# A change to a kernel

A Trainium2 kernel in Tile. Each change is traced through the code before it is run; then its result is given, and at the end why.

## The inputs

From the reference program:

~~~python
D_MODEL = 1024
BATCH = 1
SEQ = 256
DEPTH = 1
N_HEADS = 8
HEAD_DIM = 128
ATTN_WIDTH = N_HEADS * HEAD_DIM
ROPE_THETA = 10000.0
IDX_HEADS = 8
IDX_DIM = 64
IDX_TOPK_MAX = 256
Q_BLOCK = 32
SGU_GROUPS = 8
SGU_WIDTH = 1024
SGU_GROUP_DIM = SGU_WIDTH // SGU_GROUPS
CHUNK = 128
N_GROUPS = 4
EXPERTS_PER_GROUP = 8
N_EXPERTS = N_GROUPS * EXPERTS_PER_GROUP
TOP_K_INNER = 2
D_EXPERT = 256
NORM_EPS = 1e-6
SPLIT_SIZES = (ATTN_WIDTH, ATTN_WIDTH, ATTN_WIDTH,
               IDX_HEADS * IDX_DIM, IDX_DIM, IDX_HEADS,
               SGU_WIDTH, SGU_WIDTH,
               D_MODEL, D_MODEL)
D_IN_PROJ = sum(SPLIT_SIZES)
HEAD_DIM_2 = 64
A_HEADS = 4
B_HEADS = 4
C_HEADS = 8
C_KV_HEADS = 2
A_W = A_HEADS * HEAD_DIM_2
B_W = B_HEADS * HEAD_DIM_2
C_QW = C_HEADS * HEAD_DIM_2
C_KVW = C_KV_HEADS * HEAD_DIM_2
N_BRANCH = 3
IN_SIZES = (A_W, A_W, A_W, B_W, B_W, B_W, B_HEADS, C_QW, C_KVW, C_KVW, D_MODEL, D_MODEL, D_MODEL)
IN_COLS = sum(IN_SIZES)
MOBA_BLOCK = 256
def setup_inputs(seed=0):
    out = dict(first_inputs(seed))
    for name, value in second_inputs(seed + 1).items():
        if name != "x":
            out[name + "_2"] = value
    return out
def setup_inputs(seed=0):
    import zlib
    import numpy as np
    out = dict(_drawn_inputs(seed))
    spreads = {}
    factors = {'sgu_norm_g': 2.796,
     'b_router_group': 4.862,
     'b_router_expert': 3.831,
     'ln1_2': 2.712,
     'sinks_2': 5.041,
     'conv_b_2': 3.824,
     'ln2_2': 3.273}
    for name, (base, spread) in spreads.items():
        noise = np.random.default_rng([zlib.crc32(name.encode()), seed]).standard_normal(out[name].shape)
        drawn = base * np.exp(spread * noise) if base else spread * noise
        out[name] = __import__('jax').numpy.asarray(drawn.astype(out[name].dtype))
    for name, factor in factors.items():
        out[name] = (out[name] * factor).astype(out[name].dtype)
    return out
~~~

## The kernel

This version passes the check below. Parts that the changes do not touch are left out, as marked.

~~~python
import math
from contextlib import ExitStack, contextmanager
from collections import deque
import numpy as np
import concourse.bass as bass
import concourse.tile as tile
from concourse import mybir
from concourse.masks import make_identity
F32 = mybir.dt.float32
F32R = mybir.dt.float32r
BF16 = mybir.dt.bfloat16
I32 = mybir.dt.int32
U32 = mybir.dt.uint32
AF = mybir.ActivationFunctionType
OP = mybir.AluOpType
AX = mybir.AxisListType
P = 128
S = 256
NT = 2
D = 1024
KD = 8
EPS = 1e-6
BIG = 1e30
MAGIC = 12582912.0
SLOTS_A = 10
# ... lines 26 to 33 stand in the diff
        self.ntake = 0
        self.live = {}
    def add(self, dram, n, count, first=0, width=1):
        for i in range(first, first + count):
            self.items.append((dram[i], n, width))
    def add_slots(self, tile, count, width=1, last=None, first=0):
        for w in range(first, first + count):
            self.free.append((tile, w, width, last))
        self.pump()
# ... lines 43 to 56 left out
    def pump(self):
        while self.nload < len(self.items):
            src, n, width = self.items[self.nload]
            found = self.slot_for(width)
            if found is None:
                return
            t = found[0].rearrange("p a b -> p (a b)")
# ... lines 64 to 69 stand in the diff
        i = self.ntake
        self.ntake += 1
        return self.live[i][0], i
    def done(self, i):
        self.free += self.live.pop(i)[1]
        self.pump()
# ... lines 76 to 80 left out
def _build(ctx, tc, nc, a, out):
    consts = ctx.enter_context(tc.tile_pool(name="consts", bufs=1))
    psum = ctx.enter_context(tc.tile_pool(name="psum", bufs=1, space=bass.MemoryType.PSUM))
    dram = ctx.enter_context(tc.tile_pool(name="dram", bufs=1, space=bass.MemoryType.DRAM))
    big = ctx.enter_context(tc.tile_pool(name="big", bufs=1))
    def mm(shape, name="mm"):
        return psum.tile(shape, F32, name=name, tag="mm", bufs=4)
    def sm(shape, name="sm"):
        return psum.tile(shape, F32, name=name, tag="sm", bufs=4)
    def blk(n, shape, name, dt=F32):
        return big.tile(shape, dt, name=name, tag=f"B{n}", bufs=1)
    def parts(n, shape, name):
        t = blk(n, [shape[0], 2, *shape[1:]], name, F32R)
# ... lines 94 to 104 stand in the diff
    moe0 = len(ring.items)
    ring.add(a["u_exp"], 2048, 94, width=2)
    ring.add(a["u_c0"], 1024, 2)
    ring.add(a["u_exp"], 2048, 2, 94, width=2)
    moe1 = len(ring.items)
# ... lines 110 to 116 left out
    turn = [0]
    def split(wt, n):
        w = turn[0] % 3
        turn[0] += 1
        ww = big.tile([P, 2, UNIT], F32R, name="ww", tag=f"w{w}", bufs=1)
        wh, wl = ww[:, 0, :], ww[:, 1, :]
        step = n if turn[0] > 2 else n // 2
        for c in range(0, n, step):
# ... lines 125 to 130 stand in the diff
        ring.done(i)
        return ww
    def dense_a(xh, xl, pss, k0, nk, kt, c0, n, stride):
        order = [(kk, t) for kk in range(nk) for t in range(NT)]
        if k0 + nk == kt:
            order = [(kk, t) for t in range(NT) for kk in range(nk)]
        mat_a(xh, xl, pss, weights(nk * stride), order, k0, kt, c0, n, stride)
    def mat_a(xh, xl, pss, ww, order, k0, kt, c0, n, stride):
        wh, wl = ww
        for kk, t in order:
            k = k0 + kk
            rh = wh[:, kk * stride + c0:kk * stride + c0 + n]
            rl = wl[:, kk * stride + c0:kk * stride + c0 + n]
            lh = xh[:, k, t * P:(t + 1) * P]
            ll = xl[:, k, t * P:(t + 1) * P]
# ... lines 146 to 148 left out
    def mat_b(ps, xx, wh, wl, c, k, kt, first=True):
        nc.tensor.matmul(ps, wh[:, c:c + P], xx[:, 0, k, :], start=(k == 0 and first), stop=False, skip_group_check=True)
        nc.tensor.matmul(ps, wh[:, c:c + P], xx[:, 1, k, :], start=False, stop=False, skip_group_check=True)
        nc.tensor.matmul(ps, wl[:, c:c + P], xx[:, 0, k, :], start=False, stop=(k == kt - 1), skip_group_check=True)
    def chunk_b(xx, kt=KD):
        pss = [mm([P, 2, S]) for _ in range(2)]
        return pss, [lambda u=u: unit_b(pss, xx, u, weights(1024), kt) for u in range(kt // 2)]
    def unit_b(pss, xx, u, ww, kt=KD, half=None):
        order = [(kk, b) for kk in range(2) if half in (None, kk) for b in range(4)]
        if 2 * u + 2 == kt:
            order = [(kk, b) for b2 in range(2) for kk in range(2) for b in (2 * b2, 2 * b2 + 1)]
        for kk, b in order:
            mat_b(pss[b // 2][:, b % 2, :], xx, *ww, kk * 512 + b * P, 2 * u + kk, kt, b % 2 == 0)
    def run_b(xx, kt=KD):
        pss, todo = chunk_b(xx, kt)
# ... lines 164 to 166 left out
    def run_a(xh, xl, kt=KD):
        pss = [mm([P, 512]) for _ in range(NT)]
        for u in range(kt // 2):
            dense_a(xh, xl, pss, 2 * u, 2, kt, 0, 512, 512)
# ... lines 171 to 177 left out
    def times_row(dst, ps, r):
        nc.vector.tensor_tensor(dst, ps, r[:, None, :].to_broadcast([P, 2, S]), op=OP.mult)
    def hilo(hi, lo, src):
        nc.scalar.activation(hi, src, AF.Copy)
        nc.vector.tensor_tensor(lo, src, hi.bitcast(F32), op=OP.subtract)
    def evac_scaled(dst, ps, sc, eng):
        if eng:
            nc.vector.tensor_scalar(dst, ps, sc, None, op0=OP.mult)
        else:
            nc.scalar.activation(dst, ps, AF.Copy, scale=sc)
    def rms_scale(dst, ss):
        n = ss.shape[-1]
        ms = consts.tile([P, n], F32, name="ms", tag=f"ms{n}", bufs=2)
        nc.vector.tensor_scalar(ms, ss, 1.0 / D, EPS, op0=OP.mult, op1=OP.add)
        nc.gpsimd.tensor_tensor(dst, ms, mhalf[:, :n], op=OP.pow)
    h = big.tile([P, NT, D], F32, name="h", tag="h", bufs=1)
    p3s = ExitStack()
    p3 = p3s.enter_context(tc.tile_pool(name="p3", bufs=1, side="right"))
# ... lines 196 to 199 left out
    warm = blk(7, [P, P], "warm", BF16)
    nc.vector.memset(warm, 1.0)
    onec = consts.tile([P, 1], F32, name="onec")
    nc.vector.memset(onec, 1.0)
    table = consts.tile([P, 1], F32, name="table")
    nc.scalar.activation(table, onec, AF.Copy)
    pp = consts.tile([P, a["pp"].shape[1]], F32, name="pp")
    nc.scalar.dma_start(pp, a["pp"])
# ... lines 208 to 216 stand in the diff
    def ppv(name):
        o, n = PPO[name]
        return pp[:, o:o + n]
    def row(name):
        o, n = RO[name]
# ... lines 222 to 230 stand in the diff
    nc.vector.memset(mhalf, -0.5)
    halfpi = consts.tile([P, 1], F32, name="halfpi")
    nc.vector.memset(halfpi, math.pi / 2)
    def keep_warm(n, junk=None):
        w = warm if junk is None else ident.bitcast(BF16)[:, 0:P]
        if junk is None:
            junk = sm([P, P], name="junk")
        for _ in range(n):
            nc.tensor.matmul(junk, w, w, start=True, stop=True)
# ... lines 240 to 251 stand in the diff
        t1 = p3.tile([P, 512], F32, name="rt1", tag="rt1", bufs=2)
        t2 = p3.tile([P, 512], F32, name="rt2", tag="rt2", bufs=2)
        w = n * d
        cv = cost[:, t, ::st]
        sv = sin2[:, t, :, ::st]
        nc.vector.tensor_tensor(t1[:, :w].rearrange("p (g d) -> p g d", d=half),
                                ps.rearrange("p (g d) -> p g d", d=half),
                                cv[:, None, :].to_broadcast([P, 2 * n, half]), op=OP.mult)
        p4 = ps.rearrange("p (h two d) -> p h two d", two=2, d=half)
        o4 = t2[:, :w].rearrange("p (h two d) -> p h two d", two=2, d=half)
        for j in range(2):
            nc.vector.tensor_tensor(o4[:, :, j, :], p4[:, :, 1 - j, :],
                                    sv[:, j, :][:, None, :].to_broadcast([P, n, half]), op=OP.mult)
        nc.vector.tensor_tensor(dst, t1[:, :w], t2[:, :w], op=OP.add)
        if dst2 is not None:
            nc.vector.tensor_tensor(dst2, t1[:, :w], t2[:, :w], op=OP.add)
    qiT = p3.tile([P, 4, S], F32, name="qiT")
    kiT = p3.tile([P, S], F32, name="kiT")
    wi = p3.tile([P, NT, 8], F32, name="wi")
    def proj_chunk():
        pss = [mm([P, 512]) for _ in range(NT)]
        for u in range(4):
            dense_a(xh, xl, pss, 2 * u, 2, KD, 0, 512, 512)
        return pss
    def transpose_into(dst, src, n, eng):
        pt = sm([P, 4, P])
        for j in range(n):
            nc.tensor.transpose(pt[:, j, :], src[:, j * P:(j + 1) * P], ident)
        if eng == "a":
# ... lines 281 to 327 stand in the diff
    bias = [p3.tile([P, P * (t + 1)], F32, name=f"bias{t}") for t in range(NT)]
    def keep(t):
        nk = P * (t + 1)
        per = 512 // nk
        acc = p3.tile([P, S], F32, name="acc", tag="acc", bufs=1)
        for h0 in range(0, 8, per):
# ... lines 334 to 336 left out
            for j, hh in enumerate(hs):
                b0 = 64 * (hh % 2)
                nc.tensor.matmul(pscore[:, j, :], qiT[b0:b0 + 64, hh // 2, t * P:(t + 1) * P],
                                 kiT[b0:b0 + 64, :nk], start=True, stop=True)
            rel = p3.tile([P, 512], F32, name="rel", tag="rel", bufs=2)
            nc.scalar.activation(rel, pscore.rearrange("p a b -> p (a b)"), AF.Relu)
            for j, hh in enumerate(hs):
                rv = rel[:, j * nk:(j + 1) * nk]
                if hh == 0:
                    nc.vector.tensor_scalar(acc[:, :nk], rv, wi[:, t, 0:1], None, op0=OP.mult)
                else:
                    nc.vector.scalar_tensor_tensor(acc[:, :nk], rv, wi[:, t, hh:hh + 1], acc[:, :nk],
                                                   op0=OP.mult, op1=OP.add)
        wk = [p3.tile([P, S], F32, name=f"wk{i}", tag=f"wk{i}", bufs=1) for i in range(2)]
        nc.gpsimd.affine_select(out=wk[0][:, :nk], in_=acc[:, :nk], pattern=[[-1, nk]], compare_op=OP.is_ge,
                                fill=-BIG, base=t * P, channel_multiplier=1)
        for r in range(8):
            m8 = p3.tile([P, 8], F32, name="m8", tag="m8", bufs=2)
            nc.vector.max(out=m8, in_=wk[r % 2][:, :nk])
            nc.vector.match_replace(out=wk[(r + 1) % 2][:, :nk], in_to_replace=m8, in_values=wk[r % 2][:, :nk],
                                    imm_value=-2 * BIG)
        nc.vector.tensor_scalar(wk[1][:, :nk], wk[0][:, :nk], -1.5 * BIG, BIG, op0=OP.is_lt, op1=OP.mult)
# ... lines 359 to 376 stand in the diff
            nc.vector.tensor_scalar(wi[:, t, :], pkw[:, t, 64:72], rs1[:, t:t + 1], None, op0=OP.mult)
            transpose_into(kiT[:, None, t * P:(t + 1) * P], kr, 1, "a")
    def qk_rope(dst, c, pss):
        for t in range(NT):
            qr = p3.tile([P, 512], F32, name="qr", tag="qr", bufs=2)
            rope(qr, pss[t], 4, 128, t)
            transpose_into(dst[:, 4 * c:4 * c + 4, t * P:(t + 1) * P], qr, 4, "a")
# ... lines 384 to 398 stand in the diff
        if name == "v":
            late = lambda c=c, pss=pss: v_out(c, pss)
        else:
            late = lambda dst={"q": qT, "k": kT}[name], c=c, pss=pss: qk_rope(dst, c, pss)
    late()
    t5s = blk(8, [32, 2, 512], "t5s")
# ... lines 405 to 407 left out
    tb = consts.tile([32, 12], F32, name="tb")
# ... lines 409 to 416 left out
    def softmax_t(pool, ps, bias_ap, nk, scale, init, sink=None):
        lg = pool.tile([P, S], F32, name="lg", tag="lg", bufs=3)
        st = pool.tile([P, 4], F32, name="st", tag="st", bufs=6)
        nc.vector.tensor_tensor_reduce(lg[:, :nk], ps, bias_ap, -scale, init, OP.add, OP.min, st[:, 0:1])
        pr = pool.tile([P, S], F32, name="pr", tag="pr", bufs=3)
        nc.scalar.activation(pr[:, :nk], lg[:, :nk], AF.Exp, bias=st[:, 0:1], scale=-1.0, accum_out=st[:, 1:2])
        if sink is not None:
            nc.scalar.activation(st[:, 2:3], sink, AF.Exp, bias=st[:, 0:1])
# ... lines 425 to 429 left out
    sv = blk(7, [P, NT, D], "sv")
    todo = []
    for c in range(2):
        pss = [mm([P, 512]) for _ in range(NT)]
        def unit(u, c=c, pss=pss):
            dense_a(xh, xl, pss, 2 * u, 2, KD, 0, 512, 512)
            if u == 3:
                for t in range(NT):
                    evac_scaled(sv[:, t, c * 512:(c + 1) * 512], pss[t], rs1[:, t:t + 1], t)
        todo += [lambda u=u, f=unit: f(u) for u in range(4)]
    groups = [(t, hp) for t in range(NT) for hp in range(0, 8, 2)]
    def scores(t, hp):
        nk = P * (t + 1)
        prs = []
        for hh in (hp, hp + 1):
            pl = sm([P, nk])
            nc.tensor.matmul(pl, qT[:, hh, t * P:(t + 1) * P], kT[:, hh, :nk], start=True, stop=True)
            prs.append(softmax_t(p3, pl, bias[t], nk, 128 ** -0.5, FMAX))
        return prs
    prs = scores(*groups[0])
    for i, (t, hp) in enumerate(groups):
# ... lines 451 to 456 left out
        pT = p3.tile([P, 4, P], F32, name="pT", tag="pT", bufs=2)
        nc.scalar.activation(pT[:, :n, :], pt[:, :n, :], AF.Copy)
# ... lines 459 to 472 left out
    ringb = bs.enter_context(tc.tile_pool(name="ringb", bufs=1, side="right"))
    ring.add_slots(ringb.tile([P, 8, UNIT], F32, name="r"), 4, 2, moe1)
# ... lines 475 to 479 left out
    for t in range(NT):
        nc.vector.tensor_scalar(dg1[:, t * P:(t + 1) * P], ident, rs1[:, t:t + 1], None, op0=OP.mult)
# ... lines 482 to 484 left out
    nc.scalar.activation(rb1, prb, AF.Copy)
    su = blk(8, [P, 8, S], "su")
    for c in range(2):
        pss = run_b(xx)
# ... lines 489 to 494 left out
    ws = blk(0, [P, 2, D], "ws")
# ... lines 496 to 536 left out
        pss = run_a(ysh, ysl)
# ... lines 538 to 540 left out
    ringd = bs.enter_context(tc.tile_pool(name="ringd", bufs=1, side="right"))
    ring.add_slots(ringd.tile([P, 6, UNIT], F32, name="r"), 3, 2, moe1)
    for n, count, early in ((0, 1, 6), (7, 1, 26), (8, 1, 26), (34, 2, 6)):
        ring_blk(n, count, moe1 - early)
    _, mTh, mTl = parts(12, [P, 8, S], "mT")
    for c in range(2):
        pss = run_a(yTh, yTl)
# ... lines 548 to 555 left out
    ringc = ms_.enter_context(tc.tile_pool(name="ringc", bufs=1))
    ring.add_slots(ringc.tile([P, 2, UNIT], F32, name="rc"), 1, 2, moe1)
# ... lines 558 to 584 left out
    def add_to_h(c, t, c0=0, n=512):
# ... lines 586 to 628 left out
        for _ in range(n):
            q.popleft()()
    def ranked(t, i, by, cm_, first=False, last=False):
# ... lines 632 to 642 left out
    with tc.manual_schedule(engines={mybir.EngineType.PE}):
        pss = [mm([P, 512]) for _ in range(NT)]
# ... lines 645 to 651 left out
        pss = [mm([P, 512]) for _ in range(NT)]
# ... lines 653 to 663 left out
        ww = [weights(1024) for _ in range(2)]
        old_w = [(turn[0] + x) % 3 for x in range(3)]
        def give(x):
            ring.add_slots(big.tile([P, 2, UNIT], F32, name="rw", tag=f"w{old_w[x]}", bufs=1), 1, 2, moe1 - 10)
        give(0)
        mat_a(mTh, mTl, pss, ww[0], [(kk, 0) for kk in range(2)], 4, KD, 0, 512, 512)
        for t in range(NT):
            router(0, t)
        mat_a(mTh, mTl, pss, ww[1], [(kk, 0) for kk in range(2)], 6, KD, 0, 512, 512)
    with tc.manual_schedule(engines={mybir.EngineType.PE, mybir.EngineType.DVE, mybir.EngineType.Activation}):
        add_to_h(1, 0)
        squares(1, 0)
        mat_a(mTh, mTl, pss, ww[0], [(kk, 1) for kk in range(2)], 4, KD, 0, 512, 512)
# ... lines 677 to 682 left out
        mat_a(mTh, mTl, pss, ww[1], [(kk, 1) for kk in range(2)], 6, KD, 0, 512, 512)
# ... lines 684 to 702 left out
        acc = [[mm([P, 512], name="acc") for _ in range(NT)] for _ in range(2)]
        acc = [[acc[hf][t] for hf in range(2)] for t in range(NT)]
        sums_from_h(0, 0)
        for _ in range(5):
            steps(r1, 1)
            steps(r0, 1)
        ranked(0, 0, oneb, code, first=True)
        ranked(0, 0, upper, cm[:, 0, :], last=True)
        sums_from_h(0, 1)
        for _ in range(4):
            steps(r1, 1)
            steps(r0, 1)
        ranked(1, 0, oneb, code, first=True)
# ... lines 716 to 780 left out
        nc.scalar.activation(yh, py, AF.Copy, scale=gs)
        nc.vector.scalar_tensor_tensor(yl, py, gs, yh.bitcast(F32), op0=OP.mult, op1=OP.subtract)
# ... lines 783 to 790 left out
    def beyond():
# ... lines 792 to 794 left out
        with tc.If(most > 32):
# ... lines 796 to 801 left out
            with tc.For_i(0, nw, 1):
                nc.vector.tensor_scalar(cgw, cgw, 32.0, None, op0=OP.subtract)
                for e in range(32):
# ... lines 805 to 824 left out
                    for hf in range(2):
                        nc.gpsimd.dma_start(w, unit_of(24 * q + 16 + 4 * hf + j))
# ... lines 827 to 829 left out
                        scatter(hf, G, gated_rows(py, gs, 32), False)
    gg = consts.tile([P, KD], F32, name="gg")
    nc.vector.tensor_tensor(gg, ppv("gf"), ppv("ln1"), op=OP.mult)
    def choose(q):
        if q:
            cgp = m3.tile([P, 2, NT], F32, name="cgp", tag="cgp", bufs=2)
            nc.vector.tensor_scalar(cgp, cg, 1024.0 * q, None, op0=OP.subtract)
            onehot(e0, sT, slot, cgp)
    def products_in(q, junk):
        ph = sm([P, 512])
        for u in range(4):
# ... lines 841 to 844 left out
            us = [ring.take() for _ in range(2)]
# ... lines 846 to 851 left out
            for _, i in us:
                ring.done(i)
# ... lines 854 to 856 left out
    def products_out(at):
        us = [ring.take() for _ in range(2)]
        py = sm([P, 512])
        for kk in range(2):
# ... lines 861 to 864 left out
        for _, i in us:
            ring.done(i)
        return py
    def gf_rows():
        gfd = blk(8, [P, KD + 1, P], "gfd")
        one2 = gfd[:, KD, :]
        nc.vector.memset(one2, 1.0)
        gfrow = blk(7, [P, KD, P], "gfrow")
        for k in range(0, KD, 4):
# ... lines 874 to 877 left out
            nc.scalar.activation(gfrow[:, k:k + 4, :], pb, AF.Copy)
# ... lines 879 to 897 left out
    with tc.manual_schedule(engines={mybir.EngineType.PE}):
        for q in range(7):
# ... lines 900 to 903 left out
            at, G, gs, gf = group(q)
            pys = [products_out(at) for _ in range(2)]
            for hf in range(2):
                scatter(hf, G, gated_rows(pys[hf], gs, P), False)
        one2, gfrow = gf
# ... lines 909 to 921 stand in the diff
        for i, (w, x) in enumerate(((wh, 0), (wl, 0), (wh, 1))):
            for b in bs:
                c = kk * 512 + b * P
                nc.tensor.matmul(pss[b // 2][:, b % 2, :], w[:, c:c + P], xx[:, x, k, :], start=(k == 0 and b % 2 == 0 and i == 0),
                                 stop=(k == kt - 1 and i == 2), skip_group_check=True)
# ... lines 927 to 934 left out
    def high(k, pt):
        nc.scalar.activation(uu[:, 0, k, :], pt, AF.Copy, scale=gg[:, k:k + 1])
    def low(k, pt):
        nc.vector.scalar_tensor_tensor(uu[:, 1, k, :], pt, gg[:, k:k + 1], uu[:, 0, k, :].bitcast(F32),
                                       op0=OP.mult, op1=OP.subtract)
    def scatter_part(hf, c, n):
        for i, y in enumerate(ys):
            for t in range(NT):
                nc.tensor.matmul(acc[t][hf][:, c:c + n], G[:, t * P:(t + 1) * P], y[:, c:c + n], start=False, stop=(i == 1),
                                 skip_group_check=True)
    def rows_part(py, c, n):
        nc.scalar.activation(ys[0][:, c:c + n], py, AF.Copy, scale=gs)
        nc.vector.scalar_tensor_tensor(ys[1][:, c:c + n], py, gs, ys[0][:, c:c + n].bitcast(F32), op0=OP.mult, op1=OP.subtract)
    def sums_part(hf, c, n):
        for t in range(NT):
            hv = h[:, t, hf * 512 + c:hf * 512 + c + n]
            if t:
                nc.scalar.activation(hv, acc[t][hf][:, c:c + n], AF.Copy)
            else:
                nc.vector.tensor_copy(hv, acc[t][hf][:, c:c + n])
    def split_next():
        wt, i = ring.take()
        ww, wh, wl = halves(wt)
        return ww, wh, wl, i
    with tc.manual_schedule(engines={mybir.EngineType.PE, mybir.EngineType.DVE, mybir.EngineType.Activation}):
        us = [ring.take() for _ in range(2)]
        py = [sm([P, 256]) for _ in range(2)]
        for i, (w, _) in enumerate(us):
# ... lines 963 to 968 left out
        for _, i in us:
            ring.done(i)
        ys = [m3.tile([P, 512], F32R, name=n, tag=n, bufs=1) for n in ("yh", "yl")]
        uu, uh, ul = parts(12, [P, KD, S], "uu")
        w0, wh0, wl0, i0 = split_next()
        w1, wh1, wl1, i1 = split_next()
# ... lines 975 to 988 left out
        ring.done(i0)
        low(1, pts[1])
        psa = [sm([P, 2, S], name="psa") for _ in range(2)]
        unit_by_parts(psa, uu, 0, w0, 0)
# ... lines 993 to 996 left out
        unit_by_parts(psa, uu, 0, w0, 1)
# ... lines 998 to 1000 left out
        ring.done(i1)
        us = [ring.take() for _ in range(2)]
        assert ring.ntake == moe1
        w2, wh2, wl2, i2 = split_next()
# ... lines 1005 to 1007 left out
        ring.done(i2)
        py = mm([P, 512])
        for kk in range(2):
# ... lines 1011 to 1014 left out
        for _, i in us:
            ring.done(i)
        rows_part(py, 0, 512)
        unit_by_parts(psa, uu, 1, w1, 0)
        w3, wh3, wl3, i3 = split_next()
# ... lines 1020 to 1024 left out
        unit_by_parts(psa, uu, 1, w1, 1, (0, 1))
        wl3(512)
        ring.done(i3)
        pts = turn_k((4, 5, 6, 7), mm)
        unit_by_parts(psa, uu, 1, w1, 1, (2, 3))
# ... lines 1030 to 1036 left out
        ring.done(i4)
        x2 = h
        ssd = consts.tile([P, 2 * NT], F32, name="ssd")
        scr4 = blk(34, [P, 2 * NT, D], "scr")
        for t in range(NT):
            nc.scalar.activation(scr4[:, t, :], h[:, t, :], AF.Square, accum_out=ssd[:, t:t + 1])
            nc.vector.tensor_tensor(x2[:, t, :], h[:, t, :], gfrow, op=OP.mult)
# ... lines 1044 to 1047 left out
        ring.done(i5)
        for t in range(NT):
            nc.scalar.activation(scr4[:, NT + t, :], x2[:, t, :], AF.Square, accum_out=ssd[:, NT + t:NT + t + 1])
        ra = consts.tile([P, 3, NT], F32, name="ra")
        rms_scale(ra[:, 0, :], ssd[:, 0:NT])
        nc.vector.tensor_tensor(ssd[:, NT:], ssd[:, NT:], ra[:, 0, :], op=OP.mult)
        nc.vector.tensor_tensor(ssd[:, NT:], ssd[:, NT:], ra[:, 0, :], op=OP.mult)
        rms_scale(ra[:, 1, :], ssd[:, NT:])
        nc.vector.tensor_tensor(ra[:, 2, :], ra[:, 0, :], ra[:, 1, :], op=OP.mult)
        rr = ra[:, 2, :]
        for kk in range(2):
            unit_by_parts(psa, uu, 2, w2, kk)
        for kk in range(2):
            unit_by_parts(psa, uu, 3, w3, kk)
# ... lines 1062 to 1072 left out
    for t in range(NT):
        nc.vector.tensor_scalar(x2[:, t, :], x2[:, t, :], ra[:, 0, t:t + 1], None, op0=OP.mult)
# ... lines 1075 to 1077 left out
    def evac_b(dst, ps, r, back=False):
        nc.vector.tensor_tensor(dst[:, :, ::-1] if back else dst, ps, r[:, None, :].to_broadcast([P, 2, S]), op=OP.mult)
    qk = blk(0, [P, 4, 2, S], "qk")
    qa, ka, qb, kb = (qk[:, i] for i in range(4))
    qcv = blk(56, [P, 2, 4, S], "qcv")
# ... lines 1083 to 1085 left out
    pss = [mm([P, 512]) for _ in range(NT)]
    for k0, w in ((0, w4), (2, w5)):
        mat_a(uh, ul, pss, w, [(kk, t) for kk in range(2) for t in range(NT)], k0, KD, 0, 512, 512)
    prb = mm([P, S])
# ... lines 1090 to 1092 left out
    nc.scalar.activation(rb, prb, AF.Copy)
    nc.scalar.activation(rbq, prb, AF.Copy, scale=0.125)
# ... lines 1095 to 1097 left out
    tb8 = blk(8, [P, 8, S], "tb8")
    for dst, h0, n in ((tb4, 0, 4), (tb8, 4, 8)):
        nc.sync.dma_start(dst, bass.AP(tensor=drow.tensor, offset=drow.offset + h0 * 512,
                                         ap=[[1, P], [512, n], [1, S]]))
    def vab_unit(u):
        dense_a(uh, ul, pss, 2 * u, 2, KD, 0, 512, 512)
        if u == 3:
# ... lines 1105 to 1113 stand in the diff
        def scores(i):
            t, sl = groups[i]
            nk = P * (t + 1)
            prs = []
            for e in range(2):
# ... lines 1119 to 1129 left out
                else:
                    pr = softmax_t(d1, pl, b, nk, 1.0, nsink[:, hh:hh + 1], sink=sinks[:, hh:hh + 1])
                prs.append(pr)
            probs[i] = prs
        def turned(i):
# ... lines 1135 to 1141 left out
            nc.scalar.activation(pTs[i][:, :n, :], pt[:, :n, :], AF.Copy)
# ... lines 1143 to 1157 left out
    pkv = [mm([P, 260]) for _ in range(NT)]
    def key_unit(u):
        dense_a(uh, ul, pkv, 2 * u, 2, KD, 0, 260, 260)
    with tc.manual_schedule(engines={mybir.EngineType.PE}):
# ... lines 1162 to 1180 left out
        for t in range(NT):
            nc.scalar.activation(vc[:, t, :], pkv[t][:, 128:256], AF.Copy, scale=rr[:, t:t + 1])
            nc.vector.scalar_tensor_tensor(fz[:, t, :], pkv[t][:, 256:260], rr[:, t:t + 1], row("bf"), op0=OP.mult, op1=OP.add)
# ... lines 1184 to 1204 left out
        for o in (0, 64):
            nc.vector.tensor_tensor(lw[:, :, o:o + 4], lm, po, op=OP.subtract)
            nc.vector.tensor_tensor(lw[:, :, o + 32:o + 36], po, lm, op=OP.subtract)
# ... lines 1208 to 1298 left out
    _, mh2, ml2 = parts(12, [P, 8, S], "m2T")
# ... lines 1300 to 1309 left out
    e1 = e1s.enter_context(tc.tile_pool(name="e1", bufs=1, side="right"))
    lnf = e1.tile([P, D], F32, name="lnf")
# ... lines 1312 to 1318 left out
    for c in range(2):
        pss = [mm([P, 512]) for _ in range(NT)]
        for u in range(4):
            dense_a(mh2, ml2, pss, 2 * u, 2, KD, 0, 512, 512)
        for t in range(NT):
            xv = x2[:, t, c * 512:(c + 1) * 512]
            nc.vector.tensor_tensor(xv, pss[t], xv, op=OP.add)
        for k in range(4 * c, 4 * c + 4):
# ... lines 1327 to 1332 left out
            nc.vector.scalar_tensor_tensor(zl[:, k, :], pt, ln2[:, k:k + 1], zh[:, k, :].bitcast(F32),
                                           op0=OP.mult, op1=OP.subtract)
        for t in range(NT):
            junk = e1.tile([P, 512], F32, name="junk", tag="sa", bufs=2)
            nc.scalar.activation(junk, x2[:, t, c * 512:(c + 1) * 512], AF.Square, accum_out=ss3[:, t, c:c + 1])
    d2s.close()
    rs3 = consts.tile([P, NT], F32, name="rs3")
    nc.vector.tensor_tensor(ss[:, :NT], ss3[:, :, 0], ss3[:, :, 1], op=OP.add)
    rms_scale(rs3, ss[:, :NT])
# ... lines 1342 to 1345 left out
    def row_of_scales():
        prb = mm([P, S])
        nc.tensor.matmul(prb, one3, dg3, start=True, stop=True)
        nc.scalar.activation(rb3, prb, AF.Copy)
    cw = cwb[:, :132].rearrange("p (j b c) -> p j b c", b=4, c=3)
    cb = cwb[:, 132:].rearrange("p (j b) -> p j b", b=4)
    NJ = 11
    def up(j):
        wide = j < NJ - 2
        pu = [sm([P, 2, S]) for _ in range(4 if wide else 2)]
        for u in range(4):
            wh, wl = weights(1024)
            for kk in range(2):
                k = 2 * u + kk
                for b in range(4):
                    c = kk * 512 + b * P
                    if wide:
                        nc.tensor.matmul(pu[b], wh[:, c:c + P], zz[:, :, k, :], start=(k == 0), stop=False, skip_group_check=True)
                        nc.tensor.matmul(pu[b][:, 0, :], wl[:, c:c + P], zz[:, 0, k, :], start=False, stop=(k == KD - 1), skip_group_check=True)
                    else:
                        mat_b(pu[b // 2][:, b % 2, :], zz, wh, wl, c, k, KD, b % 2 == 0)
# ... lines 1367 to 1369 left out
        for b in range(4):
            xv = xs[b // 2][:, b % 2, :]
            nc.scalar.activation(xv, pu[b][:, 1, :], AF.Copy)
            nc.vector.tensor_tensor(xv, pu[b][:, 0, :], xv, op=OP.add)
        return xs
    def gated(j, pu):
        yv = [e1.tile([P, 2, S], F32, name=f"cy{i}", tag=f"cy{i}", bufs=2) for i in range(2)]
        xs = pu if j < NJ - 2 else [e1.tile([P, 2, S], F32, name=f"cx{i}", tag=f"cx{i}", bufs=2) for i in range(2)]
        for i in range(2):
            nc.vector.tensor_tensor(xs[i], pu[i], rb3[:, None, :].to_broadcast([P, 2, S]), op=OP.mult)
        for b in range(4):
            src = xs[b // 2][:, b % 2, :]
            yb = yv[b // 2][:, b % 2, :]
            nc.scalar.activation(yb, src, AF.Identity, scale=cw[:, j, b, 2:3], bias=cb[:, j, b:b + 1])
# ... lines 1384 to 1392 left out
    def down(j, act):
        ah, al = act
        ws = []
        for hf in range(2):
            wt, i = ring.take()
            ws.append(split(wt, 1024))
            ring.done(i)
        order = [(t, hf) for t in range(NT) for hf in range(2)] if j == NJ - 1 else \
            [(t, hf) for hf in range(2) for t in range(NT)]
        for t, hf in order:
            wh, wl = ws[hf]
            for c0, c1 in ((0, 256), (256, 512)) if j == NJ - 1 and t * hf else ((0, 512),):
                ac = acc[t][hf][:, c0:c1]
                for kk in range(2):
                    lh = ah[:, kk, t * P:(t + 1) * P]
                    rh = wh[:, kk * 512 + c0:kk * 512 + c1]
                    nc.tensor.matmul(ac, lh, rh, start=(j == 0 and kk == 0), stop=False, skip_group_check=True)
                    nc.tensor.matmul(ac, lh, wl[:, kk * 512 + c0:kk * 512 + c1], start=False, stop=False,
# ... lines 1411 to 1415 left out
    acc = [[mm([P, 512], name="acc") for _ in range(2)] for _ in range(NT)]
# ... lines 1417 to 1426 left out
    down(NJ - 2, act[NJ - 2])
    down(NJ - 1, act[NJ - 1])
    assert ring.ntake == len(ring.items)
    rs4 = consts.tile([P, NT], F32, name="rs4")
# ... lines 1431 to 1459 stand in the diff
    u = w.reshape(K // (kper * P), kper, P, N // ncols, ncols).transpose(3, 0, 2, 1, 4)
    return np.ascontiguousarray(u.reshape(-1, P, kper * ncols))
def _cols(v, n=None):
    return v.reshape(-1, P).T
def _bucket():
# ... lines 1465 to 1467 left out
    large = me + (np.log(f / np.float32(me)) / np.float32(math.log(4096 / me)) * np.float32(16)).astype(np.int32)
    return np.where(d < me, d, np.minimum(large, 31))
def layout(i):
# ... lines 1471 to 1473 left out
    o["x"] = x.reshape(NT, P, D)
    o["xT"] = np.ascontiguousarray(x.T.reshape(KD, P, S).transpose(1, 0, 2))
# ... lines 1476 to 1482 left out
    o["u_in"] = np.concatenate([_units(m) for m in (q, k, v, sv, su, ga, gb)])
# ... lines 1484 to 1488 left out
    u = np.concatenate([ein, eout], axis=1).reshape(96, 2, P, 1024)
    o["u_exp"] = np.ascontiguousarray(u.transpose(0, 2, 1, 3)).reshape(96, P, 2048)
    w = f["w_in_2"][0]
    qc = w[:, 1540:2052].reshape(D, 2, 4, 64).transpose(0, 2, 1, 3).reshape(D, 512)
    vab = np.concatenate([w[:, 512:768], w[:, 1280:1536]], axis=1)
    o["u_c0"] = np.concatenate([_units(w[:, 0:512]), _units(vab), _units(w[:, 768:1280])])
    c3 = np.concatenate([w[:, 2052:2180], w[:, 2180:2308], w[:, 1536:1540]], axis=1)
    o["u_c3"] = _units(c3, 260)
    o["u_c4"] = np.concatenate([_units(qc), _units(w[:, 2308:5380])])
    wpc = f["w_pc_2"][0].reshape(2, 4, 64, D).transpose(1, 0, 2, 3).reshape(512, D)
    pa, pb, pc = (_units(w_).reshape(2, -1, P, 1024) for w_ in (f["w_pa_2"][0], f["w_pb_2"][0], wpc))
    o["u_p"] = np.concatenate([pa, pb, pc], axis=1).reshape(8, P, 1024)
    o["u_wo"] = _units(f["w_o_2"][0])
    up = f["w_up_2"][0].reshape(D, 2, 11, 256).transpose(0, 2, 1, 3).reshape(D, 5632)
# ... lines 1503 to 1518 left out
    parts = dict(g1=_cols(f["norm1_g"][0]), sgu_g=_cols(f["sgu_norm_g"][0]), g2=_cols(f["norm2_g"][0]),
                 gf=_cols(f["norm_f_g"]), ln1=_cols(f["ln1_2"][0]), ln2=_cols(f["ln2_2"][0]))
    o["sel"] = sel.astype(fl)
    o["cwb"] = np.ascontiguousarray(np.concatenate([cw, cb], axis=1))
    o["pp"] = np.ascontiguousarray(np.concatenate(list(parts.values()), axis=1))
# ... lines 1524 to 1527 left out
    inv = np.power(fl(10000.0), -np.arange(0, 128, 2, dtype=fl) / fl(128))
    slot = (np.arange(4)[:, None] * 256 + np.arange(32)[None, :]).reshape(-1)
    rparts = dict(inv=inv.astype(fl), iota=np.arange(32, dtype=fl), slot=slot.astype(fl),
                  br=np.concatenate([f["b_router_expert"][0], f["b_router_group"][0]]),
                  bf=f["b_f_2"][0], sinks=f["sinks_2"][0])
# ... lines 1533 to 1538 left out
    o["sgu_b"] = f["sgu_b"][0].reshape(1, D)
    o["gf"] = f["norm_f_g"][None, :]
    o["lnf"] = f["ln_f_2"][None, :]
    wr = np.concatenate([f["w_router_expert"][0], f["w_router_group"][0]], axis=1)
# ... lines 1543 to 1567 left out
~~~

## The check

Each version is built for the chip and then run in the instruction-level simulator with its race detector on. The run must end, and the outputs must be finite and agree with the reference within bounds. A version can fail by a data race, a semaphore race, a deadlock, NaN or inf, wrong values, a read of memory that it has not written, or a refusal by the build. The simulator fills memory that was never written with NaN and refuses most reads of bytes that still belong to an earlier tile. Tile gives a tile its slot at its first write; tiles of one tag take their slots in the order in which the code first writes them, while other ready work may be reordered; a deadlock over slots is found when the kernel is built.

## Change 1, to the kernel above

~~~diff
--- before.py
+++ after.py
@@ -26,8 +26,9 @@
 SLOTS_B = 10
 UNIT = 1024
 class Ring:
-    def __init__(self, nc):
+    def __init__(self, nc, between):
         self.nc = nc
+        self.between = between
         self.items = []
         self.free = []
         self.nload = 0
@@ -64,6 +65,8 @@
             step = n if self.nload else n // 2
             for c in range(0, n, step):
                 self.nc.sync.dma_start(t[:, c:c + step], src[:, c:c + step])
+                if c + step < n:
+                    self.between()
             self.live[self.nload] = (t, found[1])
             self.nload += 1
     def take(self):
@@ -94,11 +97,11 @@
         return t, t[:, 0], t[:, 1]
     def ring_blk(n, count, last=None):
         ring.add_slots(blk(n, [P, 2 * count, UNIT], "r"), count, 2, last)
-    ring = Ring(nc)
+    ring = Ring(nc, lambda: nc.sync.dma_start(xn[:, 1, :], a["xT"][:, 1, :]))
     ring.add(a["u_in0"], 1024, 4)
-    ring.add(a["u_in"], 1024, 4)
+    ring.add(a["u_in"], 1024, 3)
     ring.add(a["u_kw"], 576, 1)
-    ring.add(a["u_in"], 1024, 52, 4)
+    ring.add(a["u_in"], 1024, 53, 3)
     ring.add(a["u_wa"], 1024, 8)
     ring.add(a["u_wb"], 1024, 8)
     ring.add(a["u_wout"], 1024, 8)
@@ -125,6 +128,13 @@
             nc.scalar.activation(wh[:, c:c + step], wt[:, c:c + step], AF.Copy)
             nc.vector.tensor_tensor(wl[:, c:c + step], wt[:, c:c + step], wh[:, c:c + step].bitcast(F32), op=OP.subtract)
         return wh, wl
+    def halves(wt, n=512):
+        w = turn[0] % 3
+        turn[0] += 1
+        ww = big.tile([P, 2, UNIT], F32R, name="ww", tag=f"w{w}", bufs=1)
+        wh, wl = ww[:, 0, :], ww[:, 1, :]
+        return (wh, wl), lambda c: nc.scalar.activation(wh[:, c:c + n], wt[:, c:c + n], AF.Copy), \
+            lambda c: nc.vector.tensor_tensor(wl[:, c:c + n], wt[:, c:c + n], wh[:, c:c + n].bitcast(F32), op=OP.subtract)
     def weights(n):
         wt, i = ring.take()
         ww = split(wt, n)
@@ -208,9 +218,11 @@
     xn = blk(0, [P, KD, S], "xn")
     ra_ = big.tile([P, SLOTS_A, UNIT], F32, name="a", tag="a", bufs=1)
     for i in range(4):
-        nc.sync.dma_start(xn[:, 2 * i:2 * i + 2, :], a["xT"][:, 2 * i:2 * i + 2, :])
-        if i < 3:
-            ring.add_slots(ra_, 1, first=i)
+        if i:
+            nc.sync.dma_start(xn[:, 2 * i:2 * i + 2, :], a["xT"][:, 2 * i:2 * i + 2, :])
+        else:
+            nc.sync.dma_start(xn[:, 0, :], a["xT"][:, 0, :])
+        ring.add_slots(ra_, 1, first=i)
     PPO = a["ppo"]
     RO = a["rowso"]
     rows = consts.tile([P, a["rows"].shape[1]], F32, name="rows")
@@ -222,9 +234,11 @@
         return rows[:, o:o + n]
     posi = consts.tile([P, NT], I32, name="posi")
     nc.scalar.dma_start(posi, a["pos"])
+    ring.add_slots(ra_, 2, first=4)
     nc.sync.dma_start(rows, bcast(a["rows"], a["rows"].shape[1]))
-    ring.add_slots(ra_, SLOTS_A - 3, first=3)
+    ring.add_slots(ra_, 1, first=6)
     nc.sync.dma_start(h, a["x"].rearrange("t p d -> p t d"))
+    ring.add_slots(ra_, SLOTS_A - 7, first=7)
     ident = consts.tile([P, P], F32, name="ident")
     make_identity(nc, ident)
     mhalf = consts.tile([P, 4], F32, name="mhalf")
@@ -240,12 +254,6 @@
     keep_warm(50)
     xx, xh, xl = parts(12, [P, KD, S], "xx")
     g1 = ppv("g1")
-    pss1 = sm([P, NT])
-    sq = blk(56, [P, KD, S], "sq")
-    for k in range(KD):
-        nc.scalar.activation(xh[:, k, :], xn[:, k, :], AF.Copy, scale=g1[:, k:k + 1])
-        nc.vector.scalar_tensor_tensor(xl[:, k, :], xn[:, k, :], g1[:, k:k + 1], xh[:, k, :].bitcast(F32),
-                                       op0=OP.mult, op1=OP.subtract)
     def rope(dst, ps, n, d, t, dst2=None):
         half = d // 2
         st = 64 // half
@@ -281,47 +289,102 @@
             nc.scalar.activation(dst, pt[:, :n, :], AF.Copy)
         else:
             nc.vector.tensor_copy(dst, pt[:, :n, :])
-    pss = [mm([P, 512]) for _ in range(NT)]
-    for u in range(4):
-        dense_a(xh, xl, pss, 2 * u, 2, KD, 0, 512, 512)
-    for k in range(KD):
-        nc.scalar.activation(sq[:, k, :], xn[:, k, :], AF.Square)
-        if k:
-            nc.gpsimd.tensor_tensor(sq[:, 0, :], sq[:, 0, :], sq[:, k, :], op=OP.add)
-    for k in range(KD):
-        nc.vector.tensor_scalar(xn[:, k, :], xn[:, k, :], g1[:, k:k + 1], None, op0=OP.mult)
-    for t in range(NT):
-        nc.tensor.matmul(pss1[:, t:t + 1], sq[:, 0, t * P:(t + 1) * P], onec, start=True, stop=True)
+    posf = consts.tile([P, NT], F32, name="posf")
+    ang, nfl, sint, cost = (p3.tile([P, NT, 64], F32, name=n) for n in ("ang", "nfl", "sint", "cost"))
+    sin2 = p3.tile([P, NT, 2, 64], F32, name="sin2")
+    sq = blk(56, [P, NT, D], "sq")
     ss = consts.tile([P, 4], F32, name="ss")
     rs1 = consts.tile([P, NT], F32, name="rs1")
-    nc.vector.tensor_copy(ss[:, :NT], pss1)
-    rms_scale(rs1, ss[:, :NT])
-    inv = row("inv")
-    posf = consts.tile([P, NT], F32, name="posf")
-    nc.vector.tensor_copy(posf, posi)
-    ang = p3.tile([P, NT, 64], F32, name="ang")
-    nfl = p3.tile([P, NT, 64], F32, name="nfl")
-    sint = p3.tile([P, NT, 64], F32, name="sint")
-    cost = p3.tile([P, NT, 64], F32, name="cost")
-    sin2 = p3.tile([P, NT, 2, 64], F32, name="sin2")
-    for t in range(NT):
-        nc.vector.tensor_scalar(ang[:, t, :], inv, posf[:, t:t + 1], None, op0=OP.mult)
-    nc.vector.tensor_scalar(nfl, ang, 1.0 / (2 * math.pi), MAGIC, op0=OP.mult, op1=OP.add)
-    nc.vector.tensor_scalar(nfl, nfl, MAGIC, None, op0=OP.subtract)
     c1 = 6.28125
     c2 = float(np.float32(round((2 * math.pi - c1) * 2 ** 21) / 2 ** 21))
     c3 = float(np.float32(2 * math.pi - c1 - c2))
-    for c in (c1, c2, c3):
-        nc.vector.scalar_tensor_tensor(ang, nfl, -c, ang, op0=OP.mult, op1=OP.add)
-    nc.vector.tensor_scalar(ang, ang, 3.1415925, -3.1415925, op0=OP.min, op1=OP.max)
-    nc.scalar.activation(sint, ang, AF.Sin)
-    nc.scalar.activation(ang, ang, AF.Abs)
-    nc.scalar.activation(cost, ang, AF.Sin, bias=halfpi, scale=-1.0)
-    for t in range(NT):
-        r = rs1[:, t:t + 1]
-        nc.vector.tensor_scalar(cost[:, t, :], cost[:, t, :], r, None, op0=OP.mult)
-        nc.vector.tensor_scalar(sin2[:, t, 0, :], sint[:, t, :], r, -1.0, op0=OP.mult, op1=OP.mult)
-        nc.vector.tensor_scalar(sin2[:, t, 1, :], sint[:, t, :], r, None, op0=OP.mult)
+    def squares_of(t):
+        nc.scalar.activation(sq[:, t, :], h[:, t, :], AF.Square, accum_out=ss[:, t:t + 1])
+    def products(pss, u, ww, order):
+        wh, wl = ww
+        for kk in range(2):
+            k = 2 * u + kk
+            for i, (x, w) in enumerate(order):
+                for t in range(NT):
+                    nc.tensor.matmul(pss[t], (xh, xl)[x][:, k, t * P:(t + 1) * P], (wh, wl)[w][:, kk * 512:kk * 512 + 512],
+                                     start=(k == 0 and i == 0), stop=(k == KD - 1 and i == 2))
+    psi = [mm([P, 512]) for _ in range(NT)]
+    psq = [mm([P, 512]) for _ in range(NT)]
+    sinks = row("sinks")
+    nsink = consts.tile([P, 8], F32, name="nsink")
+    with tc.manual_schedule(engines={mybir.EngineType.PE, mybir.EngineType.DVE, mybir.EngineType.Activation}):
+        def next_unit(step):
+            wt, i = ring.take()
+            ww, high_w, low_w = halves(wt, step)
+            for c in range(0, 1024, step):
+                high_w(c)
+                low_w(c)
+            ring.done(i)
+            return ww
+        for u in range(4):
+            def high_x(k):
+                nc.scalar.activation(xh[:, k, :], xn[:, k, :], AF.Copy, scale=g1[:, k:k + 1])
+                nc.vector.scalar_tensor_tensor(xl[:, k, :], xn[:, k, :], g1[:, k:k + 1], xh[:, k, :].bitcast(F32),
+                                               op0=OP.mult, op1=OP.subtract)
+            if u:
+                for k in (2 * u, 2 * u + 1):
+                    high_x(k)
+                ww = next_unit(512)
+            else:
+                wt, i = ring.take()
+                ww, high_w, low_w = halves(wt)
+                for k in range(2):
+                    high_x(k)
+                    high_w(512 * k)
+                    low_w(512 * k)
+                ring.done(i)
+            products(psi, u, ww, ((0, 0), (1, 0), (0, 1)))
+        w0 = next_unit(512)
+        w1 = next_unit(1024)
+        products(psq, 0, w0, ((0, 0), (0, 1), (1, 0)))
+        inv = row("inv")
+        nc.vector.tensor_copy(posf, posi)
+        for t in range(NT):
+            nc.vector.tensor_scalar(ang[:, t, :], inv, posf[:, t:t + 1], None, op0=OP.mult)
+        nc.vector.tensor_scalar(nfl, ang, 1.0 / (2 * math.pi), MAGIC, op0=OP.mult, op1=OP.add)
+        nc.vector.tensor_scalar(nfl, nfl, MAGIC, None, op0=OP.subtract)
+        w2 = next_unit(1024)
+        for c in (c1, c2, c3):
+            nc.vector.scalar_tensor_tensor(ang, nfl, -c, ang, op0=OP.mult, op1=OP.add)
+        nc.vector.tensor_scalar(ang, ang, 3.1415925, -3.1415925, op0=OP.min, op1=OP.max)
+        nc.vector.tensor_scalar(nsink, sinks, -1.0, None, op0=OP.mult)
+        products(psq, 1, w1, ((0, 0), (0, 1), (1, 0)))
+        nc.scalar.activation(sint, ang, AF.Sin)
+        nc.scalar.activation(ang, ang, AF.Abs)
+        squares_of(0)
+        squares_of(1)
+        nc.scalar.activation(cost, ang, AF.Sin, bias=halfpi, scale=-1.0)
+        products(psq, 2, w2, ((0, 0), (0, 1), (1, 0)))
+        wt, wi_i = ring.take()
+        w3 = wt[:, :KD * 72].rearrange("p (k c) -> p k c", c=72)
+        nc.vector.tensor_tensor(w3, w3, g1[:, :, None].to_broadcast([P, KD, 72]), op=OP.mult)
+        rms_scale(rs1, ss[:, :NT])
+        wq = next_unit(1024)
+        for t in range(NT):
+            r = rs1[:, t:t + 1]
+            nc.vector.tensor_scalar(cost[:, t, :], cost[:, t, :], r, None, op0=OP.mult)
+            nc.vector.tensor_scalar(sin2[:, t, 0, :], sint[:, t, :], r, -1.0, op0=OP.mult, op1=OP.mult)
+            nc.vector.tensor_scalar(sin2[:, t, 1, :], sint[:, t, :], r, None, op0=OP.mult)
+        products(psq, 3, wq, ((0, 0), (0, 1), (1, 0)))
+        qrs = [p3.tile([P, 512], F32, name="qr", tag="qr", bufs=2) for _ in range(NT)]
+        for t in range(NT):
+            rope(qrs[t], psi[t], 8, 64, t)
+        pkw = sm([P, NT, 72])
+        for t in range(NT):
+            for k in range(KD):
+                nc.tensor.matmul(pkw[:, t, :], xn[:, k, t * P:(t + 1) * P], wt[:, k * 72:(k + 1) * 72],
+                                 start=(k == 0), stop=(k == KD - 1))
+        ring.done(wi_i)
+        psq1 = [mm([P, 512]) for _ in range(NT)]
+        wq = next_unit(1024)
+        products(psq1, 0, wq, ((0, 0), (0, 1), (1, 0)))
+        for t in range(NT):
+            transpose_into(qiT[:, :, t * P:(t + 1) * P], qrs[t], 4, "a")
     qk1 = blk(34, [P, 2, 8, S], "qkT")
     qT, kT = qk1[:, 0], qk1[:, 1]
     v = blk(0, [P, NT, D], "v")
@@ -359,18 +422,7 @@
         nc.vector.tensor_scalar(wk[1][:, :nk], wk[1][:, :nk], BIG, None, op0=OP.subtract)
         nc.gpsimd.affine_select(out=bias[t], in_=wk[1][:, :nk], pattern=[[-1, nk]], compare_op=OP.is_ge,
                                 fill=-BIG, base=t * P, channel_multiplier=1)
-    def index_rope():
-        for t in range(NT):
-            qr = p3.tile([P, 512], F32, name="qr", tag="qr", bufs=2)
-            rope(qr, psi[t], 8, 64, t)
-            transpose_into(qiT[:, :, t * P:(t + 1) * P], qr, 4, "a")
-        wt, wi_i = ring.take()
-        pkw = sm([P, NT, 72])
-        for t in range(NT):
-            for k in range(KD):
-                nc.tensor.matmul(pkw[:, t, :], xn[:, k, t * P:(t + 1) * P], wt[:, k * 72:(k + 1) * 72],
-                                 start=(k == 0), stop=(k == KD - 1))
-        ring.done(wi_i)
+    def key_rope():
         for t in range(NT):
             kr = p3.tile([P, P], F32, name="kr", tag="kr", bufs=2)
             rope(kr[:, :64], pkw[:, t, :64], 1, 64, t, dst2=kr[:, 64:])
@@ -384,15 +436,17 @@
     def v_out(c, pss):
         for t in range(NT):
             nc.scalar.activation(v[:, t, c * 512:(c + 1) * 512], pss[t], AF.Copy, scale=rs1[:, t:t + 1])
-    psi = pss
-    late = index_rope
-    for name, c in (("q", 0), ("q", 1), ("k", 0), ("k", 1), ("v", 0), ("v", 1)):
-        pss = [mm([P, 512]) for _ in range(NT)]
+    late = key_rope
+    for name, c in (("q", 1), ("k", 0), ("k", 1), ("v", 0), ("v", 1)):
+        first = name + str(c) == "q1"
+        pss = psq1 if first else [mm([P, 512]) for _ in range(NT)]
         for u in range(4):
-            dense_a(xh, xl, pss, 2 * u, 2, KD, 0, 512, 512)
-            if u == (3 if name + str(c) == "q0" else 0):
+            if not first or u:
+                dense_a(xh, xl, pss, 2 * u, 2, KD, 0, 512, 512)
+            if u == 0:
                 late()
-                if name + str(c) == "q1":
+                if first:
+                    qk_rope(qT, 0, psq)
                     keep(0)
                 elif name + str(c) == "v0":
                     keep(1)
@@ -909,13 +963,6 @@
         junk = sm([P, P], name="junk")
         at, G, gs, _ = group(7, junk)
         keep_warm(10, junk)
-    def halves(wt):
-        w = turn[0] % 3
-        turn[0] += 1
-        ww = big.tile([P, 2, UNIT], F32R, name="ww", tag=f"w{w}", bufs=1)
-        wh, wl = ww[:, 0, :], ww[:, 1, :]
-        return (wh, wl), lambda c: nc.scalar.activation(wh[:, c:c + 512], wt[:, c:c + 512], AF.Copy), \
-            lambda c: nc.vector.tensor_tensor(wl[:, c:c + 512], wt[:, c:c + 512], wh[:, c:c + 512].bitcast(F32), op=OP.subtract)
     def unit_by_parts(pss, xx, u, ww, kk, bs=range(4), kt=KD):
         wh, wl = ww
         k = 2 * u + kk
@@ -1105,9 +1152,6 @@
             for t in range(NT):
                 nc.scalar.activation(vab[:, t, :], pss[t], AF.Copy, scale=rr[:, t:t + 1])
     oo, oh_, ol_ = parts(34, [P, 8, S], "oT")
-    sinks = row("sinks")
-    nsink = consts.tile([P, 8], F32, name="nsink")
-    nc.vector.tensor_scalar(nsink, sinks, -1.0, None, op0=OP.mult)
     def attention(slot0, nslots, qk, bias_of, v_of, extra=None, sink_of=None, head=lambda sl, e: 2 * sl + e):
         groups = [(t, sl) for t in range(NT) for sl in range(nslots)]
         probs, pTs, po_ = {}, {}, [None]
@@ -1431,29 +1475,43 @@
     ss4 = consts.tile([P, NT, 3], F32, name="ss4")
     x3n = blk(0, [P, NT, D], "x3n")
     wx = blk(7, [P, NT, D], "wx")
+    edge = 640
+    def scaled(t, c0, c1, act):
+        if act:
+            nc.scalar.activation(x3n[:, t, c0:c1], wx[:, t, c0:c1], AF.Copy, scale=rs4[:, t:t + 1])
+        else:
+            nc.vector.tensor_scalar(x3n[:, t, c0:c1], wx[:, t, c0:c1], rs4[:, t:t + 1], None, op0=OP.mult)
+        (nc.scalar if act and t else nc.sync).dma_start(out[t][:, c0:c1], x3n[:, t, c0:c1])
+    def summed(t, c0, c1, hf, n):
+        xv = x2[:, t, hf * 512 + c0:hf * 512 + c1]
+        nc.vector.tensor_tensor(xv, acc[t][hf][:, c0:c1], xv, op=OP.add)
+        nc.scalar.activation(x3n[:, t, hf * 512 + c0:hf * 512 + c1], xv, AF.Square, accum_out=ss4[:, t, n:n + 1])
+    def gained(t, hf):
+        c = slice(hf * 512, (hf + 1) * 512)
+        nc.vector.tensor_tensor(wx[:, t, c], x2[:, t, c], lnf[:, c], op=OP.mult)
+    ms4 = consts.tile([P, NT, 2], F32, name="ms4")
+    def mean_square(t, n):
+        if n == 2:
+            nc.vector.tensor_tensor(ss4[:, t, 0:1], ss4[:, t, 0:1], ss4[:, t, 1:2], op=OP.add)
+        nc.vector.tensor_scalar(ms4[:, t, 0:1], ss4[:, t, 0:1], 1.0 / D, EPS, op0=OP.mult, op1=OP.add)
+        nc.vector.scalar_tensor_tensor(ms4[:, t, 1:2], ss4[:, t, n:n + 1], 1.0 / D, ms4[:, t, 0:1], op0=OP.mult, op1=OP.add)
+        nc.gpsimd.tensor_tensor(rs4[:, t:t + 1], ms4[:, t, 1:2], mhalf[:, 0:1], op=OP.pow)
     with tc.manual_schedule(engines={mybir.EngineType.DVE, mybir.EngineType.Activation}):
-        for t in range(NT):
-            for hf in range(2):
-                c = slice(hf * 512, (hf + 1) * 512)
-                for c0, c1 in ((0, 512),) if t * hf == 0 else ((0, 256), (256, 512)):
-                    xv = x2[:, t, hf * 512 + c0:hf * 512 + c1]
-                    nc.vector.tensor_tensor(xv, acc[t][hf][:, c0:c1], xv, op=OP.add)
-                    i = hf + (c0 > 0)
-                    nc.scalar.activation(x3n[:, t, hf * 512 + c0:hf * 512 + c1], xv, AF.Square, accum_out=ss4[:, t, i:i + 1])
-                if t * hf == 0:
-                    (nc.gpsimd if t else nc.vector).tensor_tensor(wx[:, t, c], x2[:, t, c], lnf[:, c], op=OP.mult)
-            nc.vector.tensor_reduce(out=ss[:, 2 + t:3 + t], in_=ss4[:, t, 0:2 + t], axis=AX.X, op=OP.add)
-            rms_scale(rs4[:, t:t + 1], ss[:, 2 + t:3 + t])
-        for t in range(NT):
-            for hf in range(2):
-                c = slice(hf * 512, (hf + 1) * 512)
-                if t * hf:
-                    nc.vector.scalar_tensor_tensor(x3n[:, t, c], x2[:, t, c], rs4[:, t:t + 1], lnf[:, c], op0=OP.mult, op1=OP.mult)
-                elif t + hf == 0:
-                    nc.vector.tensor_scalar(x3n[:, t, c], wx[:, t, c], rs4[:, t:t + 1], None, op0=OP.mult)
-                else:
-                    nc.scalar.activation(x3n[:, t, c], wx[:, t, c], AF.Copy, scale=rs4[:, t:t + 1])
-                nc.sync.dma_start(out[t][:, c], x3n[:, t, c])
+        summed(0, 0, 512, 0, 0)
+        gained(0, 0)
+        summed(0, 0, 512, 1, 1)
+        gained(0, 1)
+        mean_square(0, 1)
+        summed(1, 0, 512, 0, 0)
+        gained(1, 0)
+        scaled(0, 0, 512, True)
+        summed(1, 0, 256, 1, 1)
+        summed(1, 256, 512, 1, 2)
+        gained(1, 1)
+        mean_square(1, 2)
+        scaled(0, 512, D, True)
+        scaled(1, 0, edge, True)
+        scaled(1, edge, D, False)
     e1s.close()
 def _units(w, ncols=512, kper=2):
     K, N = w.shape
~~~

### Trace

1. The hunks, in order.
- `Ring` gains a `between` callback, fired between the halves of a load.
- The `Ring(...)` lambda loads `xn[:, 1, :]`. The `u_in` items become 3, then `u_kw`, then 53 from index 3.
- `halves(wt, n=512)` moves up (tags `w0..w2`); the old copy goes.
- The `xT` loads and `add_slots` calls are re-cut (B0, `ra_`).
- `pss1`, the old `sq` and the in-place scaling of `xn` go.
- A manual block for PE, DVE and Activation now does psi, psq, the angles, the squares from `h`, `pkw` and the first unit of psq1 (PSUM tags `mm`, `sm`; B56; `qr`).
- `index_rope` becomes `key_rope`, and the q/k/v loop starts at q1.
- `sinks` and `nsink` move up.
- The tail is rewritten with `summed`, `gained`, `mean_square`, `scaled` and a new tile `ms4`.

2. Does `between` fire once, with `xn` bound? `step = n if self.nload else n // 2` halves only item 0. At c=0, 512 < 1024 fires it; at c=512, 1024 < 1024 is false. For later items c+step equals n. The printed `add` only appends, so the first pump comes from `add_slots(ra_, 1, first=0)`, after `xn = blk(0, ...)`. Columns of `xn` loaded: 0, then 1 by the callback, then 2:4, 4:6 and 6:8. All eight are written.

3. Are the slots of `ra_` each added once? First 0..3 singly, then 4 and 5, then 6, then `SLOTS_A - 7` = 3 from 7, which is 7..9. Ten in all. The first ten items are four of `u_in0`, `u_in` 0..2, `u_kw`, `u_in` 3 and 4, as wide as those slots.

4. Does the order of takes match the items? psi takes 0..3; `w0, w1, w2` take `u_in` 0, 1, 2; `wt, wi_i` takes item 7, which is `u_kw`; `wq` takes `u_in` 3 for `products(psq, 3, ...)`; the next `wq` takes `u_in` 4 for psq1 unit 0. The q1 loop skips `dense_a` at u=0 and takes 5, 6, 7. The totals 3+53 and 4+52 are both 56, so all later items keep their order. The turn count is also unchanged: `u_kw` was never split, and 4+4+1 units now go through `halves`.

5. Can the `w` tags deadlock under the fixed order? Turns 0..3 give w0, w1, w2, w0. Turn 3 needs u=0's products, which are earlier in PE order. `w0` takes tag w1 (u=1 products issued), `w1` takes tag w2 (u=2 issued), `w2` takes tag w0 (u=3 issued). The first `wq` takes tag w1, freed by `products(psq, 0, ...)`; the second takes tag w2, freed by `products(psq, 1, ...)`. Every release stands before the write that needs it, so no cycle forms.

6. PSUM: psi and psq fill the four `mm` slots. psq1 needs two, given back when psi has been read. `rope(qrs[t], psi[t], 8, 64, t)` precedes `products(psq1, 0, ...)` in the code; it needs `cost`, `sin2` and psi, none of which waits on psq1. Then k0 needs psq's slots, and `qk_rope(qT, 0, psq)` runs at q1, u=0, before them and before `keep(0)`. The bank of `pscore` is in lines left out; whichever tag it has, psq has been read before `keep(0)`, as in the old order. In `sm`, junk, `pkw` and two transposes make four, with junk finished early.

7. Accumulation flags. psi: start at k=0, i=0; stop at k=7, i=2. Each of the two t's has its own tile, a full 2 KiB bank. The Trainium skill's PSUM page says a first matmul clears the bits of its whole bank over its quadrants, so two groups open in one bank over the same quadrants, each with its own start, would lose sums; here none share. Its matmul lines are left out, but the call with k0 and kt is the earlier one. `pkw` puts two t groups into one bank, yet t=0 finishes all eight k before t=1 starts; the clear touches bits, not data.

8. Does the index key product keep its values? `xn` is no longer multiplied by g1; instead `w3` multiplies `wt` by `g1[:, :, None]`, per partition and per k. Row k*128+p of the weight gets the gain of that same row, so the sum is equal. 576 columns were loaded and 8*72 = 576 are touched. The DVE write precedes the PE reads through the tile, and `ring.done(wi_i)` follows the matmuls. It is F32 against F32.

9. Does `rs1` keep its values? `ss[:, t:t+1]` is now the row sum of squares of `h[:, t, :]`, and `h` is loaded from `a["x"]` with rows t, p. The old sum took squares of `xn` before scaling, over the same elements. Both columns are written by `accum_out` before `rms_scale(rs1, ss[:, :NT])`. `sq` is [P, 2, 1024], 8 KiB per partition, the size of the old [P, 8, 256].

10. Trigonometry. `inv`, `posf`, `ang`, `nfl` run as before; Abs overwrites `ang` only after `sint` reads it, then `cost` reads it. Both engines run in code order: ACT waits for the clamp on DVE, DVE's scaling of `cost` waits for ACT, and ACT's work before it needs nothing from that scaling. The Pool `pow` in `rms_scale` stands before the first read of `rs1`. The loop closes nowhere.

11. New reads elsewhere: `nsink` reads `row("sinks")` after the `rows` load. `wi` is still written in `key_rope` before `keep(0)`, `kiT` also. `qiT` is written by the transposes at the end of the block. `qrs` uses both slots of `qr`, and `qk_rope` asks for them again after those transposes. `xn` in B0 is last read by `pkw`, before `v_out` writes `v`.

12. Tail, t=0: `ss4` 0 and 1 are written; `mean_square(0, 1)` gives ss0/D + EPS, then adds ss1/D. t=1: squares go to 0, 1, 2; with n=2 column 1 is added into 0, then column 2 is added. Every part is counted once and EPS once. `wx` gets all four halves by `gained` before its reads.

13. Output columns: t=0 gets 0:512 and 512:1024; t=1 gets 0:640 and 640:1024. Squares use `x3n` as scratch and come earlier on ACT than ACT's scaled values of the same bytes. For 640:1024 of t=1, DVE overwrites ACT's scratch: is that ordered? DVE needs `rs4`, which needs both t=1 sums, hence those Squares; Tile also tracks the overlap. The stores go out on sync and scalar over disjoint ranges, each after its producer.

14. Does the tail cycle? ACT's `scaled(0, 0, 512, True)` waits on `rs4[0]`, made from Squares issued earlier; DVE's sums for t=1 wait only on PE and not on that. The `ms4` operands are [P, 1] in SBUF, legal for DVE and Pool. It adds 16 data bytes, and two `rms_scale` calls with n=1 go, so space hardly moves.

15. Forecast: no fault was found. The riskiest access is psq1's first write into psi's banks inside the fixed order; the `rope(qrs[t], psi[t], 8, 64, t)` loop standing before `products(psq1, 0, ...)` closes it. The version should pass; what remains is the unseen lines of `take` and `mat_a`.

Verdict before the run: it passes the check (chance of passing: 88 in 100).

### Result

The version passed the check. It also gave the right result on a Trainium2 chip.

## Why change 1 passed

A near version read memory that it had not written, or went out of bounds:

~~~text
RuntimeError: Attempt to read data for sbuf tensor a_82 (id: 12) accessed memory that's partially uninitialized
~~~

From that version to this one:

~~~diff
--- before.py
+++ after.py
@@ -100,7 +100,7 @@
     ring = Ring(nc, lambda: nc.sync.dma_start(xn[:, 1, :], a["xT"][:, 1, :]))
     ring.add(a["u_in0"], 1024, 4)
-    ring.add(a["u_in"], 1024, 4)
+    ring.add(a["u_in"], 1024, 3)
     ring.add(a["u_kw"], 576, 1)
-    ring.add(a["u_in"], 1024, 52, 4)
+    ring.add(a["u_in"], 1024, 53, 3)
     ring.add(a["u_wa"], 1024, 8)
     ring.add(a["u_wb"], 1024, 8)
~~~

The place most likely to break was the match between the order of `ring.add` and the order of `take`. A take carries no name: `i = self.ntake` returns the next item. The block takes four `u_in0`, then `w0`, `w1`, `w2`, then `wt, wi_i` as eighth (index 7), then `wq`. With `ring.add(a["u_in"], 1024, 3)`, index 7 is `u_kw` and index 8 is `u_in` 3, loaded over all 1024 columns.

The near version adds four `u_in` first. Index 7 is then `u_in` 3, of which `w3` touches 576 loaded columns, so nothing is refused there. Index 8 is `u_kw`: only columns 0 to 575 are loaded, while `next_unit(1024)` reads `wt[:, c:c + n]` over 0 to 1023. Columns 576 to 1023 of a first-use slot of `ra_` (named "a") were never written. The message names tensor `a_82` as partially uninitialized; it names no instruction, so this reader is the likely one.

The kernel before the change had the four-first order too, and was right: there `index_rope` took `u_kw` only after unit 3 of q0, the ninth take. The deciding rule is the code's positional take; the refusal is the checker's.

The trace in hindsight. Step 4 decided it by pairing index 7 with `u_kw` and index 8 with `u_in` 3.

Step 3, "as wide as those slots": `u_kw` loads 576 of the slot's 1024 columns, the gap the near version read. Step 13, "both t=1 sums": there are three, filling `ss4` columns 0, 1 and 2. Step 14, "wait only on PE": `x2` is also read earlier by ACT's Square into `junk`, which must finish before DVE rewrites it, and in DVE's fixed order the t=1 sums stand behind `mean_square(0, 1)`, which waits for ACT's Squares of t=0; no cycle follows, since those ACT reads are issued earlier.

Steps 6 and 7 rested partly on left-out lines (`pscore`'s tag, the matmuls of `mat_a`). The simulator pass settles these for the checker; the chip gave the right result too. Step 15 counts `take` among the unseen lines, but it is printed whole: its `def` line ends a hunk of the diff and its body follows in the kernel.

To carry over. When takes from a positional prefetch ring are reordered, list item and take by index and compare each item's loaded columns with the columns its reader touches, most of all around an item narrower than its slot.
